# A change to a kernel

A Trainium2 kernel in Tile. Each change is traced through the code before it is run; then its result is given, and at the end why.

## The inputs

From the reference program:

~~~python
D_MODEL = 1024
BATCH = 1
SEQ = 512
DEPTH = 2
HEAD_DIM = 64
SB_HEADS = D_MODEL // HEAD_DIM
SW_Q_HEADS = D_MODEL // HEAD_DIM
SW_KV_HEADS = max(1, SW_Q_HEADS // 8)
SW_GROUP = SW_Q_HEADS // SW_KV_HEADS
SW_IN = (SW_Q_HEADS + 2 * SW_KV_HEADS) * HEAD_DIM
WINDOW = 128
BLOCK = 128
ROPE_THETA = 500000.0
ROT_DIM = HEAD_DIM // 4
D_FF = ((8 * D_MODEL // 3 + 255) // 256) * 256
N_MIXERS = 2
N_SB_LAYERS = (DEPTH + 1) // 2
N_SW_LAYERS = DEPTH // 2
EPS = 1e-6
DEPTH_2 = 1
CHUNK = 64
N_META = 16
N_PAD = CHUNK - N_META
SSD_EXPAND = 2
SSD_D_INNER = SSD_EXPAND * D_MODEL
SSD_HEAD_DIM = 64
SSD_N_HEADS = SSD_D_INNER // SSD_HEAD_DIM
SSD_N_GROUPS = 8
SSD_HEADS_PER_GROUP = SSD_N_HEADS // SSD_N_GROUPS
SSD_D_STATE = 128
SSD_CONV_W = 4
SSD_CONV_DIM = SSD_D_INNER + 2 * SSD_N_GROUPS * SSD_D_STATE
SC_WIDTH = D_MODEL
SC_CONV_W = 3
N_BRANCH = 2
PEER_HEADS = 8
PEER_N_KEYS = 128
PEER_N_EXPERTS = PEER_N_KEYS * PEER_N_KEYS
PEER_D_KEY = 256
PEER_TOPK = 16
def setup_inputs(seed=0):
    out = dict(first_inputs(seed))
    for name, value in second_inputs(seed + 1).items():
        if name != "x":
            out[name + "_2"] = value
    return out
def setup_inputs(seed=0):
    import zlib
    import numpy as np
    out = dict(_drawn_inputs(seed))
    spreads = {}
    factors = {'sw_q_gain': 7.105,
     'sw_k_gain': 7.379,
     'sw_sinks': 45.138,
     'ssd_conv_b_2': 5.909,
     'ssd_d_2': 16.78,
     'ssd_norm_2': 4.543,
     'ln_ffn_2': 3.38}
    for name, (base, spread) in spreads.items():
        noise = np.random.default_rng([zlib.crc32(name.encode()), seed]).standard_normal(out[name].shape)
        drawn = base * np.exp(spread * noise) if base else spread * noise
        out[name] = __import__('jax').numpy.asarray(drawn.astype(out[name].dtype))
    for name, factor in factors.items():
        out[name] = (out[name] * factor).astype(out[name].dtype)
    return out
~~~

## The kernel

This version passes the check below. Parts that the changes do not touch are left out, as marked.

~~~python
import math
from contextlib import ExitStack, contextmanager
import concourse.bass as bass
import numpy as np
import concourse.tile as tile
from concourse import mybir
F32 = mybir.dt.float32
F32R = mybir.dt.float32r
BF = mybir.dt.bfloat16
I32 = mybir.dt.int32
U32 = mybir.dt.uint32
AF = mybir.ActivationFunctionType
OP = mybir.AluOpType
# ... lines 14 to 17 left out
T = 512
# ... lines 19 to 22 left out
NM = 16
TM = T + NM
HM = TM // 2
def halves(a, like):
    return a.rearrange("p (a b) -> p a b", a=2) if len(like.shape) == 3 else a
class Kernel:
    def __init__(self, tc, ctx, ins, sections):
# ... lines 30 to 34 left out
        self.main = ctx.enter_context(tc.tile_pool(name="main", bufs=1))
        self.wp = ctx.enter_context(tc.tile_pool(name="wp", bufs=1))
        self.chunks = []
        for name, first, n in sections:
            for c in range(n):
                self.chunks.append((name, first + c))
        self.raw = {}
# ... lines 42 to 48 left out
        self.xm = [self.main.tile([128, TM], F32, name=f"x{k}", tag=f"x{k}") for k in range(KD)]
        self.x = [t[:, NM:] for t in self.xm]
        self.consts()
    def name(self, p):
        self.uid += 1
        return f"{p}_{self.uid}"
# ... lines 55 to 58 left out
    def consts(self):
        nc, m = self.nc, self.main
# ... lines 61 to 71 left out
        t = pool.tile([128, 1024], F32, name=f"raw{i}", tag="raw", bufs=3)
        src = self.ins[name]
        self.nc.sync.dma_start(t, src[c])
        self.raw[i] = t
    def conv_chunk(self):
# ... lines 77 to 80 left out
        if i < len(self.chunks):
            while self.n_dma <= min(i + self.RAW - 2, len(self.chunks) - 1):
                self.dma_chunk()
            hi = self.wp.tile([128, 1024], F32R, name=f"hi{i}", tag="hi", bufs=self.CV)
            lo = self.wp.tile([128, 1024], F32R, name=f"lo{i}", tag="lo", bufs=self.CV)
            self.nc.scalar.copy(hi, self.raw[i])
            self.cv[i] = (hi, lo)
        self.lower(i - 1)
        self.dma_chunk()
    def lower(self, i):
        if i in self.raw:
            hi, lo = self.cv[i]
            self.lo_engine.tensor_tensor(lo, self.raw.pop(i), hi.bitcast(F32), op=OP.subtract)
# ... lines 94 to 97 left out
    def take(self, name, n=1, ahead=True):
# ... lines 99 to 102 left out
        if o == 0:
            self.cv.pop(i - 2, None)
            if ahead:
                self.convert_ahead()
        hi, lo = self.cv[i]
        s = slice(o * 128, (o + n) * 128)
        return hi[:, s], lo[:, s]
    def mm3(self, out, a, b, start, stop):
        ah, al = a
        bh, bl = b
        mm = self.nc.tensor.matmul
        mm(out, ah, bh, start=start, stop=False)
        mm(out, ah, bl, start=False, stop=False)
        mm(out, al, bh, start=False, stop=stop)
    def split(self, pool, src, tag, bufs, n=T, lo_engine=None):
        hi = pool.tile([128, n], F32R, name=self.name("sh"), tag=tag + "h", bufs=bufs)
        lo = pool.tile([128, n], F32R, name=self.name("sl"), tag=tag + "l", bufs=bufs)
        self.nc.scalar.copy(hi, src)
        (lo_engine or self.nc.vector).tensor_tensor(lo, src, hi.bitcast(F32), op=OP.subtract)
        return hi, lo
    def norm_begin(self, gain, wide=False):
        self.xg = [None] * KD
        self.ngain = gain
        self.nacc = None
        self.wide = wide
    def norm_tile(self, k, squares=True):
        nc = self.nc
        n = TM if self.wide else T
        x = self.xm[k] if self.wide else self.x[k]
        g = self.ngain[:, k:k + 1]
        hi = self.main.tile([128, TM], F32R, name=self.name("xh"), tag=f"xh{k}")[:, :n]
        lo = self.main.tile([128, TM], F32R, name=self.name("xl"), tag=f"xl{k}")[:, :n]
        nc.scalar.activation(hi, x, AF.Copy, scale=g)
        nc.vector.scalar_tensor_tensor(lo, x, g, hi.bitcast(F32), op0=OP.mult, op1=OP.subtract)
        self.xg[k] = (hi, lo)
        if squares:
            self.norm_square(k, nc.gpsimd)
    def norm_square(self, k, engine):
        nc = self.nc
        n = TM if self.wide else T
        x = self.xm[k] if self.wide else self.x[k]
        first = self.nacc is None
        sq = self.main.tile([128, TM], F32, name=self.name("sq"), tag="nacc" if first else "sq", bufs=1 if first else 2)[:, :n]
        nc.scalar.activation(sq, x, AF.Square)
        if first:
            self.nacc = sq
        else:
            engine.tensor_tensor(self.nacc, self.nacc, sq, op=OP.add)
    def rsqrt_guess(self, ms, n, parts=128):
        nc = self.nc
        ln = self.main.tile([128, TM], F32, name=self.name("ln"), tag="sq", bufs=2)[:parts, :n]
        r0 = self.main.tile([128, TM], F32, name=self.name("r0"), tag="sq", bufs=2)[:parts, :n]
        self.table("natural_log_exp_and_others")
        nc.scalar.activation(halves(ln, ms), ms, AF.Ln, bias=self.eps[:parts])
        nc.scalar.activation(r0, ln, AF.Exp, scale=-0.5)
        return ln, r0
    def rsqrt_refine(self, pool, ms, n, tag, guess, bufs=1, parts=128):
        nc = self.nc
        ln, r0 = guess
        r = pool.tile([128, n], F32, name=self.name("r"), tag=tag, bufs=bufs)[:parts]
# ... lines 163 to 166 left out
    def rsqrt(self, pool, ms, n, tag, bufs=1, parts=128):
        return self.rsqrt_refine(pool, ms, n, tag, self.rsqrt_guess(ms, n, parts), bufs, parts)
    def norm_end(self, psum, tag, bufs=None):
        ms = psum.tile([128, T], F32, name=self.name("ms"), tag=tag, **({"bufs": bufs} if bufs else {}))
        self.nc.tensor.matmul(ms, self.ones, self.nacc, start=True, stop=True)
        self.rstd = self.rsqrt(self.main, ms, T, "rstd")
    def norm_end_in(self, ms):
        for i in range(2):
            self.nc.tensor.matmul(ms[:, i, :HM], self.ones, self.nacc[:, i * HM:i * HM + HM], start=True, stop=True)
        self.rstd = self.rsqrt(self.main, ms[:, :, :HM], TM, "rstd")
    def ffn(self, i, j, ahead, side=iter(()), late=False):
        nc, tc = self.nc, self.tc
        gu, dn = f"gu{i}{j}", f"dn{i}{j}"
        with tc.tile_pool(name=self.name("ffn"), bufs=1, reuse_waits="tile") as sb, \
                tc.tile_pool(name=self.name("ffnp"), bufs=2, space=PSUM, reuse_waits="tile") as ps:
            for half in range(2):
                act = []
                for f in range(FH):
                    pg = ps.tile([128, T], F32, name=self.name("pg"), tag="g")
                    pu = ps.tile([128, T], F32, name=self.name("pu"), tag="u")
                    for p in (pg, pu):
                        for k in range(KD):
                            self.mm3(p, self.take(gu), self.xg[k], k == 0, k == KD - 1)
                        if half == 0 and f == 0 and p is (pu if late else pg):
# ... lines 191 to 200 left out
                    act.append(self.split(sb, ru, f"act{f}", 1))
# ... lines 202 to 218 left out
class SB(Kernel):
    def consts(self):
        super().consts()
        nc, m = self.nc, self.main
        it = m.tile([128, TM], F32, name="it", tag="sq", bufs=2)[:, :128]
# ... lines 224 to 235 left out
        self.ntri = m.tile([128, 128], F32R, name="ntri")
        nc.vector.tensor_scalar(self.ntri, it, 0.0, -1.0, op0=OP.is_le, op1=OP.mult)
        self.nones = m.tile([128, 128], F32R, name="nones")
        nc.vector.tensor_scalar(self.nones, it, 0.0, -1.0, op0=OP.mult, op1=OP.add)
    def rstd_columns(self, ps, tag):
        nc = self.nc
        pc = ps.tile([128, 8], F32, name=self.name("pc"), tag=tag)
        for t in range(4):
            nc.tensor.matmul(pc[:, 2 * t:2 * t + 2], self.rstd[:, t * 128:(t + 1) * 128], self.e0,
                             start=True, stop=True)
        rcol = self.main.tile([128, 8], F32, name=self.name("rcol"), tag="rcol")
        nc.vector.tensor_copy(rcol, pc)
        return rcol
    ZOFF = (0, 512, 1024, 896)
    def sb_attention(self, ahead):
        nc, tc = self.nc, self.tc
        mm = nc.tensor.matmul
        with tc.tile_pool(name="sb", bufs=1, reuse_waits="tile") as sb, \
                tc.tile_pool(name="aps", bufs=1, space=PSUM, reuse_waits="tile") as ps:
# ... lines 255 to 266 stand in the diff
                        yield
                if held:
                    yield
# ... lines 270 to 278 stand in the diff
                    for to, src in ((rows, hi), (others, hi if j % 2 else lo)):
                        nc.sync.dma_start(both[to, e].bitcast(F32), src[rows].bitcast(F32))
                cur[j] = (both, lo)
                yield
            def vproj(c, banks=None):
                w = []
                def evac(u, p):
                    for e in range(2):
                        t = 2 * u + e
                        r = self.rcol[:, 2 * t:2 * t + 1]
                        to = vs[c, t] = sb.tile([128, 2, 4, 64], F32R, name=self.name("v"), tag=f"v{t}", bufs=2)
                        src = p[:, e * 256:e * 256 + 256].rearrange("p (a b d) -> p a b d", a=2, b=2)
                        nc.scalar.activation(to[:, :, 0::3], src, AF.Copy, scale=r)
                        for b in range(2):
# ... lines 293 to 299 stand in the diff
                        for e in range(2):
                            t = 2 * u + e
                            s = slice(t * 128, t * 128 + 128)
                            xh, xl = self.xg[k]
                            self.mm3(p[:, e * 256:e * 256 + 256], (xh[:, s], xl[:, s]), w[k],
                                     k == 0 and e == 0, k == KD - 1 and e == 1)
                        if k == 3:
                            if u:
                                self.convert_ahead()
                            yield
                    if banks is None:
                        evac(u, p)
                    yield
                if banks:
                    for u in range(2):
                        evac(u, banks[u])
                        yield
            PO = {}
# ... lines 318 to 324 stand in the diff
                        o = (d - 1) % 3 * 512
                        PO[d] = PO["z"][:, o:o + 512]
                for p in range(p0, p1):
                    self.mm3(PO[d], self.take("sbo"), (oh[p], ol[p]), p == 0, p == 7)
            Z, S, W, PV = {}, {}, {}, {}
            def cols(i):
# ... lines 331 to 341 stand in the diff
                mm(second, self.idb, self.mstrict2, start=False, stop=True)
                mm(z[:, 1024:1152], self.idb, self.mstrict, start=False, stop=True)
                zz = z[:, :1280]
                a = S[h] = sb.tile([128, 1280], F32, name=self.name("a"), tag="a", bufs=2)
                nc.scalar.activation(a, zz, AF.Abs)
                nc.scalar.activation(a, a, AF.Exp, scale=-1.0)
                nc.scalar.activation(a, a, AF.Ln, bias=1.0)
            def logs(h):
                a = S[h]
                nc.vector.scalar_tensor_tensor(a, Z[h][:, :1280], 0.0, a, op0=OP.max, op1=OP.add)
                sh = sb.tile([128, 1280], F32R, name=self.name("sh"), tag="sh", bufs=1)
# ... lines 353 to 369 stand in the diff
                    for n in range(2):
                        mm(z[:, c], self.ntri, S[h][0][n][:, c], start=False, stop=False, skip_group_check=True)
                    for n in range(2):
                        mm(z[:, c.start + 128:cols(i).stop], self.nones, S[h][i + 1][n], start=False, stop=n == 1,
                           skip_group_check=True)
                e = sb.tile([128, 1280], F32, name=self.name("e"), tag="a", bufs=2)
                nc.scalar.activation(e, z[:, :1280], AF.Exp)
                eh = sb.tile([128, 1280], F32R, name=self.name("eh"), tag="eh", bufs=1)
                nc.scalar.copy(eh, e)
                el = sb.tile([128, 1280], F32R, name=self.name("el"), tag="el", bufs=1)
                nc.gpsimd.tensor_tensor(el, e, eh.bitcast(F32), op=OP.subtract)
                W[h] = (eh, el)
            def values(h):
                p, odd = divmod(h, 2)
# ... lines 384 to 390 stand in the diff
                    for n in range(2):
                        mm(pv[:, i * 128:512], v, W[h][n][:, cols(i)], start=i == 0 and n == 0, stop=i == 3 and n == 1)
                nc.scalar.copy(oh[p][rows], pv[rows])
                lo = ol[p][rows]
                nc.vector.tensor_tensor(lo, pv[rows], oh[p][rows].bitcast(F32), op=OP.subtract)
                nc.vector.tensor_tensor(lo, pv[others], lo.bitcast(F32), op=OP.add)
            def filler():
                for n in SB_FILL:
                    yield from proj(n) if n < 16 else vproj(n - 16)
            first = three()
            at = [first[:, o:o + 512] for o in (0, 512, 1024)]
            q0, k0, v0, q1 = proj(0, None, True), proj(1, at[0], True), vproj(0, at[1:]), proj(2, three()[:, :512])
            for _ in range(2):
                next(q0)
            self.norm_end(ps, "pv")
            for _ in range(2):
                next(k0)
            self.rcol = self.rstd_columns(ps, "pv")
            next(q0)
# ... lines 410 to 418 left out
            parts = {"score": score, "logs": logs, "values": values, "cumsum": cumsum}
# ... lines 420 to 422 left out
            for s in range(18):
                for f, lag in SB_SLOT:
# ... lines 425 to 429 left out
                    elif 0 <= s - lag < 16:
                        parts[f]((s - lag) ^ 1)
# ... lines 432 to 437 left out
            for ds in ((0,), (1, 2, 3), (4, 5), (6,), (7,)):
# ... lines 439 to 441 left out
                for d in ds:
                    nc.vector.scalar_tensor_tensor(self.x[d], PO[d], 1.0, self.x[d], op0=OP.mult, op1=OP.add)
# ... lines 444 to 450 left out
def blocks(w, order):
    K, M = w.shape
# ... lines 453 to 464 left out
def sb_sections():
    out = [("sbqk", 0, 2), ("sbv", 0, 2), ("sbqk", 2, 1)]
    q = 3
    for n in SB_FILL:
        if n < 16:
            out.append(("sbqk", q, 1))
            q += 1
        else:
            out.append(("sbv", 2 * (n - 16), 2))
# ... lines 474 to 489 left out
def shape_constants():
# ... lines 491 to 503 left out
    parts = {"perm": perm, "blk64": blk, "m0": m0, "m1": m1, "freq": freq[:, None], "sgn": sgn[:, None]}
    at, cols = {}, []
    n = 0
    for name, v in parts.items():
        at[name] = slice(n, n + v.shape[1])
        n += v.shape[1]
        cols.append(v.astype(np.float32))
    return np.ascontiguousarray(np.concatenate(cols, 1)), at
class SW(SB):
    def rope_tables(self, sb):
# ... lines 514 to 529 left out
        for bits in (5, 13, 21, 29):
            c = math.floor(rest * 2 ** bits) / 2.0 ** bits
            cs.append(c)
            rest -= c
        cs.append(rest)
# ... lines 535 to 555 left out
    def sw_attention(self, ahead):
        nc, tc = self.nc, self.tc
        mm = nc.tensor.matmul
        with tc.tile_pool(name="sw", bufs=1, reuse_waits="tile") as sb:
# ... lines 560 to 564 left out
            with tc.tile_pool(name="swps", bufs=1, space=PSUM, reuse_waits="tile") as ps:
                st = {}
                def bank(tag, n=T, bufs=1):
                    return ps.tile([128, n], F32, name=self.name(tag), tag=tag, bufs=bufs)
                def proj(j):
                    p = bank("pj", bufs=2)
# ... lines 571 to 579 left out
                    if j != 1:
                        sq = sb.tile([128, T], F32, name=self.name("sq"), tag="qsq", bufs=2)
                        nc.scalar.activation(sq, q, AF.Square)
                        st["sq", j] = sq
                    yield
                def normed(j):
                    if not 0 <= j < 10:
                        return
                    ms = st["ms", j] = bank("mp")
                    mm(ms, self.c("blk64"), st["sq", j], start=True, stop=True)
# ... lines 590 to 612 left out
                def rope_end(j):
# ... lines 614 to 622 left out
                    hi, lo = self.split(sb, q, "qr", 1, lo_engine=nc.gpsimd)
                    both = sb.tile([128, 2, T], F32R, name=self.name("qb"), tag="qb", bufs=2)
                    for e in range(2):
                        rows = slice(64 * e, 64 * e + 64)
                        move(both[rows, e], hi[rows])
                        move(both[64 - 64 * e:128 - 64 * e, e], lo[rows])
                    st["r", j] = both
                def spread_keys():
                    st["kd"] = []
                    for g in range(2):
                        kh, kl = (sb.tile([128, T], F32R, name=f"k{n}{g}") for n in "hl")
                        own, other = slice(64 * g, 64 * g + 64), slice(64 - 64 * g, 128 - 64 * g)
                        k = st["r", 0][own]
                        nc.scalar.copy(kh[own], k)
                        nc.vector.tensor_tensor(kl[own], k, kh[own].bitcast(F32), op=OP.subtract)
                        move(kh[other], kh[own])
                        move(kl[other], kl[own])
                        st["kd"].append((kh, kl))
                def value_tokens():
                    p = bank("mp")
# ... lines 643 to 645 left out
                    nc.scalar.copy(vt, p)
                    st["vt"] = vt
                def score(h):
# ... lines 649 to 651 left out
                    z = [bank("sca"), bank("scb")]
                    both, (kh, kl) = st["r", j], st["kd"][h // 8]
                    for n in range(4):
                        k0 = max(n - 1, 0) * 128
                        t, k = slice(n * 128, n * 128 + 128), slice(k0, k0 + 256)
                        out = z[n // 2][:, n % 2 * 256:n % 2 * 256 + 256]
                        mm(out, both[:, h % 2, t], kl[:, k], start=True, stop=False)
                        mm(out, both[:, h % 2, t], kh[:, k], start=False, stop=True)
# ... lines 660 to 670 left out
                def scales(h):
# ... lines 672 to 676 left out
                    for n in range(4):
                        c = slice(0, 256 if n else 128)
                        nc.vector.tensor_scalar(s[:, n, c], s[:, n, c], den[:, n:n + 1], None, op0=OP.mult)
                def weights(h):
# ... lines 681 to 683 left out
                    pt = [bank("pta"), bank("ptb")]
# ... lines 685 to 689 left out
                    nc.scalar.copy(w[:, :512], pt[0])
                    nc.scalar.copy(w[:, 512:], pt[1][:, :384])
                    st["w", h] = w
                def values(h):
# ... lines 694 to 696 left out
                    if not odd:
                        st["o"] = bank("o")
                    g = h // 8
                    rows = slice(64 * odd, 64 * odd + 64)
                    o, w, vt = st["o"], st["w", h], st["vt"]
                    for t in (0, 2, 1, 3):
                        c = slice(t * 128, min(t * 128 + 256, 512))
                        mm(o[rows, c], vt[:, t * 128 + 64 * g:t * 128 + 64 * g + 64], w[:, 2 * t * 128:min(2 * t * 128 + 256, 896)],
# ... lines 705 to 707 left out
                PO = {}
                def out_part(d, p0, p1):
                    if d not in PO:
                        if d in (3, 4):
                            PO[d] = bank("sca" if d == 3 else "scb")
                        else:
                            PO[d] = bank("mp") if d in (2, 7) else bank("pj", bufs=2)
                    for p in range(p0, p1):
                        self.mm3(PO[d], self.take("swo"), (oh[p], ol[p]), p == 0, p == 7)
# ... lines 717 to 755 left out
                for ds in SW_LAST:
# ... lines 757 to 759 left out
                    for d in ds:
                        nc.vector.scalar_tensor_tensor(self.x[d], PO[d], 1.0, self.x[d], op0=OP.mult, op1=OP.add)
                        ahead(d)
    def split2(self, pool, src, name):
        hi = pool.tile([128, T], F32R, name=name + "h")
        lo = pool.tile([128, T], F32R, name=name + "l")
        self.nc.scalar.copy(hi, src)
        self.nc.vector.tensor_tensor(lo, src, hi.bitcast(F32), op=OP.subtract)
        return hi, lo
    def sw_setup(self, pool):
        a, self.at = shape_constants()
        self.cst = pool.tile([128, a.shape[1]], F32, name="cst")
# ... lines 772 to 785 left out
NG = 8
COLS = {}
_n = 0
for _name, _w in (("gains", 48), ("ln_mix", 8), ("ln_ffn", 8), ("convw", 128), ("convb", 32), ("d", 16), ("normg", 16),
                  ("scw", 24), ("qkg", 2)):
    COLS[_name] = slice(_n, _n + _w)
    _n += _w
NCOLS = _n
STARTS = (0, 16, 144, 272, 400)
ENDS = (16, 144, 272, 400, 528)
PLAN = [
    [("scores",), ("rows",), ("means",)],
# ... lines 798 to 813 left out
def merged(main, filler):
    for n in main:
# ... lines 816 to 821 left out
class Mix(SW):
    def load_cols(self):
        self.cols = self.main.tile([128, NCOLS], F32, name="cols")
        self.nc.sync.dma_start(self.cols, self.ins["cols"])
    def col(self, name, i=None, n=1):
        c = self.cols[:, COLS[name]]
        return c if i is None else c[:, i:i + n]
    def mix(self, ahead):
        nc, tc = self.nc, self.tc
        mm = nc.tensor.matmul
        v = nc.vector
        with ExitStack() as ctx:
            sb = ctx.enter_context(tc.tile_pool(name="mix", bufs=1, reuse_waits="tile"))
            ps = ctx.enter_context(tc.tile_pool(name="mixps", bufs=1, space=PSUM, reuse_waits="tile"))
            def tile(tag, n, bufs=1, dt=F32):
                return sb.tile([128, n], dt, name=self.name(tag), tag=tag, bufs=bufs)
            def wide():
                return ps.tile([128, 2, 512], F32, name=self.name("pj"), tag="pj", bufs=2)
            def bank(tag="m", bufs=3):
                return ps.tile([128, T], F32, name=self.name(tag), tag=tag, bufs=bufs)
# ... lines 842 to 845 left out
            def project(section, is_wide, evac):
                p = wide()
                for k in range(KD):
# ... lines 849 to 851 left out
                    if is_wide:
                        for i in range(2):
                            s = slice(i * HM, i * HM + HM)
# ... lines 855 to 857 left out
                    if k == 3:
                        while late:
                            late.pop(0)()
# ... lines 861 to 869 left out
            ah = sb.tile([128, TM], F32R, name="ah")
            al = sb.tile([128, TM], F32R, name="al")
# ... lines 872 to 878 left out
            with ExitStack() as ssd_ctx:
                ss = ssd_ctx.enter_context(tc.tile_pool(name="ssd", bufs=1, reuse_waits="tile"))
                def stile(tag, n, bufs=1, dt=F32, parts=128):
                    return ss.tile([parts, n], dt, name=self.name(tag), tag=tag, bufs=bufs)
# ... lines 883 to 891 left out
                xpad = [stile(f"xpad{i}", TM + 3) for i in range(2)]
# ... lines 893 to 895 left out
                def proj_group(g):
                    G[g] = {}
                    def conv(which, ct, bufs):
                        def evac(p):
                            t = xpad[ct % 2]
                            scaled(t[:, 3:], p, True)
                            c = stile("x" + which, TM, bufs)
                            w = self.col("convw", 4 * ct, 4)
                            nc.scalar.activation(c, t[:, 3:], AF.Identity, scale=w[:, 3:4], bias=self.col("convb", ct))
                            def taps():
                                for k in range(3):
                                    v.scalar_tensor_tensor(c, t[:, 2 - k:TM + 2 - k], w[:, 2 - k:3 - k], c,
                                                           op0=OP.mult, op1=OP.add)
                                G[g][which] = c
                            late.append(taps)
# ... lines 911 to 923 left out
                def out_group(g):
                    for d in range(0, KD, 2):
# ... lines 926 to 930 left out
                        if g == 0:
                            nc.scalar.copy(out, po)
# ... lines 933 to 935 left out
                def scan(g):
                    d = G[g]
                    B, C, X, Z = d["b"], d["c"], (d["0"], d["1"]), (d["z0"], d["z1"])
                    M, CS, Y, post_in = {}, {}, {}, []
                    xdt, xde, S = {}, {}, {}
                    bt, cb = stile("bt", T), stile("cb", T)
                    def rows_of_b():
                        m = bank()
# ... lines 944 to 946 left out
                        nc.scalar.copy(bt[:NM, :128], m[:NM, :128])
                        nc.scalar.copy(bt[:, 128:], m[:, 128:])
                    def scores():
                        m = bank()
                        for c in range(1, 5):
                            t = slice(STARTS[c], ENDS[c])
                            mm(m[:, c * 128 - 128:c * 128], B[:, t], C[:, t], start=True, stop=True)
                        nc.scalar.copy(cb, m)
                    def steps_of(c, q, r):
                        return dcol[:r, c, q, 4 * g:4 * g + 4][:, :, None].to_broadcast([r, 4, 64])
                    def rows_of_x(*cs):
                        m = bank()
# ... lines 959 to 972 left out
                    def states(*cs):
                        m = bank()
                        for j, c in enumerate(cs):
                            r = ENDS[c] - STARTS[c]
                            mm(m[:, j * 256:j * 256 + 256], bt[:r, c * 128:c * 128 + 128], xde[c], start=True, stop=True)
                        for j, c in enumerate(cs):
                            new = stile(f"st{c}", 256)
                            src = m[:, j * 256:j * 256 + 256]
                            if c == 0:
                                nc.scalar.copy(new, src)
                            else:
                                old = S[c].rearrange("p (h q) -> p h q", h=4)
# ... lines 985 to 987 left out
                            S[c + 1] = new
                    def decay(r):
                        h = 4 * g + r
                        m = bank()
                        for i, a in enumerate((ah, al)):
                            mm(m, sel[:, h:h + 1].to_broadcast([128, 128]), a[:, NM:], start=i == 0, stop=i == 1)
# ... lines 994 to 996 left out
                        rows = slice(64 * odd, 64 * odd + 64)
                        nc.scalar.activation(CS[i][rows], m[rows], AF.Exp)
                        q = stile("M", T, 2)
                        for c in range(1, 5):
                            s = slice(c * 128 - 128, c * 128)
                            v.scalar_tensor_tensor(q[:, s], m[:, s], dcol[:, c, 2, h:h + 1], smask,
                                                   op0=OP.subtract, op1=OP.min)
# ... lines 1004 to 1008 left out
                    def product(r):
                        i, odd = divmod(r, 2)
                        if not odd:
                            Y[i] = bank("y", 1)
                        rows = slice(64 * odd, 64 * odd + 64)
                        hs = slice(64 * r, 64 * r + 64)
                        for c in range(1, 5):
                            out = Y[i][rows, c * 128 - 128:c * 128]
                            s = slice(c * 128 - 128, c * 128)
                            mm(out, xdt[c][:, hs], M[r][:, s], start=True, stop=True)
                    def earlier(i):
                        m = bank()
                        for c in range(1, 5):
                            s = slice(c * 128 - 128, c * 128)
                            mm(m[:, s], S[c][:, 128 * i:128 * i + 128], C[:, STARTS[c]:ENDS[c]], start=True, stop=True)
                        v.tensor_tensor(CS[i], CS[i], m, op=OP.mult)
                    def post(i):
# ... lines 1026 to 1029 left out
                        sq = self.main.tile([128, TM], F32, name=self.name("sq"), tag="sq", bufs=2)[:, :T]
                        nc.scalar.activation(sq, y, AF.Square)
                        post_in.append((y, sq))
# ... lines 1033 to 1039 left out
                    parts = {"rows": rows_of_b, "scores": scores, "x": rows_of_x, "states": states, "decay": decay,
# ... lines 1041 to 1043 left out
                    for step in PLAN:
                        for f, *args in step:
                            parts[f](*args)
# ... lines 1047 to 1052 left out
                def square_means(g):
                    m = G[g]["ms"] = bank()
                    for i in range(2):
                        mm(m, ones256, G[g]["post"][i][1], start=i == 0, stop=i == 1)
                    G[g]["guess"] = self.rsqrt_guess(m, T)
                def normed(g):
# ... lines 1059 to 1064 left out
                    for i in range(2):
                        y = d["post"][i][0]
                        hi = stile(f"yyh{i}", T, dt=F32R)
                        lo = stile(f"yyl{i}", T, dt=F32R)
                        nc.scalar.copy(hi, y)
                        nc.gpsimd.tensor_tensor(lo, y, hi.bitcast(F32), op=OP.subtract)
                        d["y"].append((hi, lo))
# ... lines 1072 to 1074 left out
                steps = self.scan_steps(wide, bank, ah[:32], al[:32], dcol, elb, ones1)
# ... lines 1076 to 1080 left out
                while late:
                    late.pop(0)()
# ... lines 1083 to 1087 left out
                for g in range(NG):
                    parts = [proj_group(g + 1) if g + 1 < NG else take_n(sc_gen, 12)]
                    if g:
                        parts.append(out_group(g - 1))
                    merged(scan(g), chain(*parts))
# ... lines 1093 to 1099 left out
            sb = ctx.enter_context(tc.tile_pool(name="mix2", bufs=1, reuse_waits="tile"))
            self.sc_tile = lambda tag, n: tile("sc" + tag, n, 1)
            for i in range(3, KD):
                ysc3.append((tile(f"yscH{i}", T, dt=F32R), tile(f"yscL{i}", T, dt=F32R)))
            for _ in sc_gen:
                pass
            while late:
                late.pop(0)()
            self.lo_engine = v
            mg = []
            for d in range(KD):
                gates = []
                for i in range(2):
                    def evac(p):
# ... lines 1114 to 1116 left out
                        gates.append(t)
                    for _ in project("scg", False, evac):
                        pass
                po = bank()
# ... lines 1121 to 1125 left out
                mg.append(self.split(sb, gates[0], f"mg{d}", 1))
            self.table_now = None
            for d in range(KD):
                po = bank()
# ... lines 1130 to 1133 left out
    def scan_steps(self, wide, bank, ah, al, dcol, elb, ones1):
        nc, tc = self.nc, self.tc
        mm, v = nc.tensor.matmul, nc.vector
        with tc.tile_pool(name="dts", bufs=1, reuse_waits="tile") as ds:
# ... lines 1138 to 1144 left out
            new = lambda n: ds.tile([32, TM], F32, name=n)
# ... lines 1146 to 1151 left out
            nc.scalar.copy(wh, wd)
            v.tensor_tensor(wl, wd, wh.bitcast(F32), op=OP.subtract)
            self.norm_end_in(ms)
            p = [bank() for _ in range(2)]
            for k in range(KD):
                xh, xl = self.xg[k]
                for i in range(2):
                    s = slice(i * HM, i * HM + HM)
                    self.mm3(p[i][:32, :HM], (wh[:, k], wl[:, k]), (xh[:, s], xl[:, s]), k == 0, k == KD - 1)
            yield
            for i in range(2):
                s = slice(i * HM, i * HM + HM)
# ... lines 1164 to 1174 left out
            nc.scalar.copy(ah, ac)
            yield
            v.tensor_tensor(al, ac, ah.bitcast(F32), op=OP.subtract)
# ... lines 1178 to 1185 left out
            m = bank()
# ... lines 1187 to 1192 left out
            m = bank()
            mm(m[:, :160], ones1[:32], ed.rearrange("p a b -> p (a b)"), start=True, stop=True)
            v.tensor_copy(elb, m[:, :160].rearrange("p (a b) -> p a b", a=5))
    def short_conv(self, project, scaled, late, ysc):
# ... lines 1197 to 1199 left out
        for i in range(KD):
            t = {}
            def keep(name, w):
                def evac(p):
                    t[name] = self.sc_tile(name, TM if w else T)
# ... lines 1205 to 1214 left out
            def finish(p):
                keep("b", False)(p)
                v.tensor_tensor(a, a, t["b"], op=OP.mult)
                hi, lo = ysc[i]
# ... lines 1219 to 1249 left out
def pack_cols(norm_gains, ln_mix, ln_ffn, conv_w, conv_b, d_skip, normg, sc_w, qg, kg):
# ... lines 1251 to 1254 left out
    parts = [tiles(norm_gains, 1), tiles(ln_mix, 1), tiles(ln_ffn, 1), tiles(conv_w, 4), tiles(conv_b, 1),
# ... lines 1256 to 1261 left out
TD = T - G0
ROWS = 5
NH = 16
class Peer(Mix):
    def peer(self, out):
        nc, tc = self.nc, self.tc
        mm = nc.tensor.matmul
        v = nc.vector
        with ExitStack() as ctx:
# ... lines 1271 to 1273 left out
            keep = ctx.enter_context(tc.tile_pool(name="peer", bufs=1, reuse_waits="tile"))
# ... lines 1275 to 1278 left out
            rows = keep.tile([128, 128], U32, name="rows")
# ... lines 1280 to 1286 left out
            def bank(tag):
                return ps.tile([128, T], F32, name=self.name(tag), tag=tag, bufs=3)
# ... lines 1289 to 1311 left out
            def key_scores(m, q):
# ... lines 1313 to 1318 left out
                for t in range(4):
                    waiting.append((sv[t][:, m], si[t][:, m], s[:, t * 128:t * 128 + 128], 128))
            def some_top16(n):
                top16([waiting.pop(0) for _ in range(min(n, len(waiting)))])
# ... lines 1323 to 1328 left out
            def turn(k, first):
# ... lines 1330 to 1355 left out
            for k in range(KD):
                hi = self.main.tile([128, TM], F32R, name=self.name("xh"), tag=f"xh{k}")[:, :TD]
                lo = self.main.tile([128, TM], F32R, name=self.name("xl"), tag=f"xl{k}")[:, :TD]
# ... lines 1359 to 1363 left out
            def experts():
                held = []
# ... lines 1366 to 1475 left out
            def gates():
                route.close()
                late["hp"] = ctx.enter_context(tc.tile_pool(name="stay", bufs=1, reuse_waits="tile"))
                with tc.tile_pool(name="gates", bufs=2, reuse_waits="tile") as gp:
# ... lines 1480 to 1555 left out
            def second_phase():
# ... lines 1557 to 1561 left out
                late["bp"] = self.more = ctx.enter_context(tc.tile_pool(name="phaseb", bufs=4, reuse_waits="tile"))
# ... lines 1563 to 1595 left out
            def prepare(n):
# ... lines 1597 to 1602 left out
                hi = bp.tile([128, TD], F32R, name=self.name("ah"), tag="ah", bufs=3)
                lo = bp.tile([128, TD], F32R, name=self.name("al"), tag="al", bufs=3)
# ... lines 1605 to 1647 left out
            def finished(t, parts):
                ms = fin.tile([128, 6], F32, name=self.name("ms"), tag="ms", bufs=2)
                sq = [self.main.tile([128, TM], F32, name=self.name("sqf"), tag=f"xl{2 * t + i}")[:, :T] for i in range(2)]
# ... lines 1651 to 1688 left out
def pack_peer(w_q, keys, u, vv):
# ... lines 1690 to 1694 left out
    pv = np.ascontiguousarray(np.asarray(vv).reshape(128, 128, 1024).transpose(1, 0, 2))
# ... lines 1696 to 1704 left out
def body(tc, ins, out):
    with ExitStack() as ctx:
# ... lines 1707 to 1733 left out
        with tc.tile_pool(name="sws", bufs=1, reuse_waits="tile") as sws:
            k.sw_setup(sws)
            with tc.tile_pool(name="ropes", bufs=1, reuse_waits="tile") as ropes:
# ... lines 1737 to 1762 left out
    arrays, aps = {}, {}
# ... lines 1764 to 1766 left out
        aps[n] = nc.dram_tensor(f"in_{n}_dram", v.shape, mybir.dt.from_np(v.dtype), kind="ExternalInput").ap()
# ... lines 1768 to 1772 left out
~~~

## The check

Each version is built for the chip and then run in the instruction-level simulator with its race detector on. The run must end, and the outputs must be finite and agree with the reference within bounds. A version can fail by a data race, a semaphore race, a deadlock, NaN or inf, wrong values, a read of memory that it has not written, or a refusal by the build. The simulator fills memory that was never written with NaN and refuses most reads of bytes that still belong to an earlier tile. Tile gives a tile its slot at its first write; tiles of one tag take their slots in the order in which the code first writes them, while other ready work may be reordered; a deadlock over slots is found when the kernel is built.

## Change 1, to the kernel above

~~~diff
--- before.py
+++ after.py
@@ -255,12 +255,20 @@
             vs = {}
             oh, ol = [None] * 8, [None] * 8
             cur = {}
-            def bank(tag):
+            kz = [[sb.tile([128, T], F32R, name=f"kz{i}{e}") for e in range(2)] for i in range(2)]
+            for i in range(2):
+                for e in range(2):
+                    others = slice(64 - 64 * e, 128 - 64 * e)
+                    nc.gpsimd.tensor_scalar(kz[i][e][others], self.x[0][others], 0.0, None, op0=OP.mult)
+            free, turn = ["pj", "pv"], [0]
+            def bank():
+                turn[0] += 1
+                tag = free[turn[0] % len(free)]
                 return ps.tile([128, T], F32, name=self.name(tag), tag=tag)
             def three():
                 return ps.tile([128, 1536], F32, name=self.name("z"), tag="z", bufs=2)
             def proj(j, p=None, held=False):
-                p = bank("pj") if p is None else p
+                p = bank() if p is None else p
                 for k in range(KD):
                     self.mm3(p, self.take("sbqk"), self.xg[k], k == 0, k == KD - 1)
                     if k == 3:
@@ -270,9 +278,14 @@
                 q = self.main.tile([128, TM], F32, name=self.name("q"), tag="sq", bufs=2)[:, :T]
                 nc.vector.scalar_tensor_tensor(q, p, 1.0 if j % 2 else 0.125, self.rstd, op0=OP.mult, op1=OP.mult)
                 hi = sb.tile([128, T], F32R, name=self.name("qh"), tag="qh", bufs=1)
-                lo = sb.tile([128, T], F32R, name=self.name("ql"), tag="kl" if j % 2 else "ql", bufs=1 + j % 2)
-                nc.scalar.copy(hi, q)
-                nc.vector.tensor_tensor(lo, q, hi.bitcast(F32), op=OP.subtract)
+                if j % 2:
+                    lo = kz[j // 2 % 2]
+                    for e in range(2):
+                        rows = slice(64 * e, 64 * e + 64)
+                        nc.vector.tensor_tensor(lo[e][rows], q[rows], hi[rows].bitcast(F32), op=OP.subtract)
+                else:
+                    lo = self.main.tile([128, TM], F32R, name=self.name("ql"), tag="sq", bufs=2)[:, :T]
+                    nc.vector.tensor_tensor(lo, q, hi.bitcast(F32), op=OP.subtract)
                 both = sb.tile([128, 2, T], F32R, name=self.name("qb"), tag="kb" if j % 2 else "qb", bufs=2)
                 for e in range(2):
                     rows, others = slice(64 * e, 64 * e + 64), slice(64 - 64 * e, 128 - 64 * e)
@@ -293,7 +306,7 @@
                             nc.vector.scalar_tensor_tensor(to[:, :, 1 + b], src[:, :, b], r,
                                                            to[:, :, 3 * b].bitcast(F32), op0=OP.mult, op1=OP.subtract)
                 for u in range(2):
-                    p = bank("pj") if banks is None else banks[u]
+                    p = bank() if banks is None else banks[u]
                     for k in range(KD):
                         if u == 0:
                             w.append(self.take("sbv", 2, ahead=k < 4))
@@ -318,7 +331,12 @@
             def out_part(d, p0, p1):
                 if d not in PO:
                     if d in (0, 6, 7):
-                        PO[d] = bank("pv" if d == 7 else "pj")
+                        if d == 6:
+                            free[:] = [PO["held"], free[0]]
+                            turn[0] = 1
+                        PO[d] = bank()
+                        if d == 0:
+                            PO["held"] = free.pop(turn[0] % 2)
                     else:
                         if d in (1, 4):
                             PO["z"] = three()
@@ -331,11 +349,10 @@
                 return slice(self.ZOFF[i], self.ZOFF[i] + 512 - 128 * i)
             def score(h):
                 z = Z[h] = three()
-                rows = slice((h % 2) * 64, (h % 2) * 64 + 64)
                 (qs, _), (ks, kl) = cur[h // 2 * 2], cur[h // 2 * 2 + 1]
                 for i in range(4):
                     s, t = slice(i * 128, i * 128 + 128), slice(i * 128, 512)
-                    mm(z[:, cols(i)], kl[rows, s], qs[rows, h % 2, t], start=i < 3, stop=False)
+                    mm(z[:, cols(i)], kl[h % 2][:, s], qs[:, h % 2, t], start=i < 3, stop=False)
                     mm(z[:, cols(i)], ks[:, h % 2, s], qs[:, h % 2, t], start=False, stop=False)
                 mm(z[:, :128], self.idb, self.mstrict, start=False, stop=True)
                 second = z[:, 512:1024].rearrange("p (a b) -> p a b", b=128)[:, 0::3]
@@ -353,17 +370,17 @@
                 nc.vector.tensor_copy(sh, a)
                 sl = sb.tile([128, 1280], F32R, name=self.name("sl"), tag="sl", bufs=1)
                 nc.vector.tensor_tensor(sl, a, sh.bitcast(F32), op=OP.subtract)
-                u = sb.tile([128, 640], F32, name=self.name("u"), tag="u", bufs=1)
-                add = nc.gpsimd.tensor_tensor
-                nc.gpsimd.tensor_copy(u[:, :128], a[:, 1024:1152])
-                add(u[:, 128:256], a[:, 1152:1280], a[:, 896:1024], op=OP.add)
-                nc.gpsimd.tensor_copy(u[:, 256:384], a[:, 512:640])
-                add(u[:, 384:640], a[:, 640:896], u[:, :256], op=OP.add)
-                uh = sb.tile([128, 640], F32R, name=self.name("uh"), tag="uh", bufs=1)
-                nc.vector.tensor_copy(uh, u)
-                ul = sb.tile([128, 640], F32R, name=self.name("ul"), tag="ul", bufs=1)
-                add(ul, u, uh.bitcast(F32), op=OP.subtract)
-                S[h] = (sh, sl), (uh[:, 256:640], ul[:, 256:640]), (uh[:, :256], ul[:, :256]), (sh[:, 896:1024], sl[:, 896:1024])
+                add = nc.vector.tensor_tensor
+                add(a[:, 1152:1280], a[:, 1152:1280], a[:, 896:1024], op=OP.add)
+                add(a[:, 640:896], a[:, 640:896], a[:, 1024:1280], op=OP.add)
+                parts = []
+                for c, uh in ((slice(512, 896), self.main.tile([128, TM], F32R, name=self.name("uh"), tag="nacc")[:, :384]),
+                              (slice(1024, 1280), sb.tile([128, 256], F32R, name=self.name("uh"), tag="uh", bufs=1))):
+                    nc.vector.tensor_copy(uh, a[:, c])
+                    ul = sb.tile([128, uh.shape[1]], F32R, name=self.name("ul"), tag=f"ul{len(parts)}", bufs=1)
+                    nc.gpsimd.tensor_tensor(ul, a[:, c], uh.bitcast(F32), op=OP.subtract)
+                    parts.append((uh, ul))
+                S[h] = (sh, sl), *parts, (sh[:, 896:1024], sl[:, 896:1024])
             def cumsum(h):
                 z = Z[h]
                 for i, c in enumerate((slice(0, 512), slice(512, 1024), slice(1024, 1280))):
@@ -384,7 +401,7 @@
                 if h ^ 1 not in PV:
                     oh[p] = sb.tile([128, T], F32R, name=f"oh{p}")
                     ol[p] = sb.tile([128, T], F32R, name=f"ol{p}")
-                pv = PV[h] = bank("pv")
+                pv = PV[h] = bank()
                 rows, others = slice(64 * odd, 64 * odd + 64), slice(64 - 64 * odd, 128 - 64 * odd)
                 for i in range(4):
                     v = vs[h // 4, i][:, p % 2, 2 * odd:2 * odd + 2].rearrange("p a b -> p (a b)")
~~~

### Trace

1. The diff, hunk by hunk.
   - Hunk 1: adds four resident `kz` tiles [128, 512] F32R in `sb`, each zeroed on its `others` half by GpSimd. `bank(tag)` becomes `bank()`, which alternates over `free = ["pj", "pv"]`. `proj` calls `bank()`.
   - Hunk 2: in `proj`, odd `j` writes the low part into `kz[j // 2 % 2]`, and even `j` writes it into a `main` tile of tag `sq`. The tags `kl` and `ql` go, and so does `nc.scalar.copy(hi, q)`.
   - Hunk 3: `vproj` uses `bank()`.
   - Hunk 4: `out_part` takes banks from `free` and removes or restores the held one.
   - Hunk 5: `score` uses the zero-padded `kl[h % 2]` over 128 partitions.
   - Hunk 6: `logs` forms its sums in place in `a`, puts `uh` in tag `nacc` of `main` and in tag `uh` of `sb`, and adds `ul0` and `ul1`.
   - Hunk 7: `values` uses `bank()`.

2. `kz` zeros. `tensor_scalar(kz[i][e][others], self.x[0][others], 0.0, None, op0=OP.mult)` reads SBUF and writes SBUF, so GpSimd is legal here. For e=0, `others` is partitions 64 to 127, and the later subtract fills `rows` 0 to 63. For e=1 the halves swap. Every partition of each `kz` therefore has a writer, and finite `x` gives zeros. This closes on `others = slice(64 - 64 * e, 128 - 64 * e)`.

3. First bank handed out. `turn` starts at [0]. `bank()` runs `turn[0] += 1` and then `tag = free[turn[0] % len(free)]`. The first call has turn 1, and 1 % 2 = 1, so the tag is "pv". The removed call was `bank("pj")`. Which caller comes first? `q0 = proj(0, None, True)` is a generator with `p` None. `k0` gets `at[0]`, `vproj(0, at[1:])` gets banks, and `proj(2, three()[:, :512])` gets a slice. The first `bank()` therefore runs at the first `next(q0)`, and q0 accumulates in "pv".

4. Who else uses "pv" while q0 holds it? By hand:
   - First `next(q0)`: matmuls k=0..3 write the pv tile, then the generator yields at `if k == 3`.
   - Second `next(q0)`: k=4..7, then it yields at `if held`. The tile is full and nothing has read it.
   - `self.norm_end(ps, "pv")`: `ms = psum.tile(..., tag=tag)` with no `bufs`, so the pool's `bufs=1` applies. Its first write is `matmul(ms, self.ones, self.nacc, ...)`, and it needs the one slot of "pv".
   - That slot comes free only after q0's last accessor, `scalar_tensor_tensor(q, p, ..., self.rstd, ...)`, which runs at the third `next(q0)`.

5. Can that last accessor run before `ms` gets its slot? It reads `self.rstd`, which `norm_end` sets by `self.rstd = self.rsqrt(self.main, ms, T, "rstd")`, and that reads `ms`. So `ms` waits for q0's tile, q0's tile waits for the read of `p`, that read waits for `rstd`, and `rstd` waits for `ms`. The cycle lies in data dependencies and a single slot, so reordering ready work cannot open it. `rstd_columns(ps, "pv")` would queue behind the same slot. In the old code q0 stood in "pj", so no such cycle existed. This is a deadlock over slots.

6. The `hi` tile in `proj`. `hi = sb.tile(..., tag="qh", bufs=1)` remains, and `nc.scalar.copy(hi, q)` is removed. The new lines write `lo[e][rows]` or `lo`, and both read `hi...bitcast(F32)`. The following `dma_start(both[to, e]..., src[rows]...)` reads `hi` as well. The nine old lines and fourteen new ones are all printed, and none of them writes `hi`. Every projection therefore reads a tile that was never written. This is a second certain fault, of kind G.

7. Low part for even `j`. Tag `sq` of `main` has two slots, with q in one and `lo` in the other. The next tile of that tag waits until q and `lo` have been read, and their readers need no further `sq` tile. It closes without a cycle.

8. `out_part` banks. At d=0 `bank()` increments `turn`, and `free.pop(turn[0] % 2)` removes that same index, so the held tag leaves the list and `values` uses the other one. At d=6 `free[:] = [held, other]` and `turn[0] = 1`, so the call gives turn 2, index 0, which is the held tag. d=7 gives index 1. The indices agree with the intent.

9. `score` operands. `kl[h % 2][:, s]` spans 128 partitions, as does `qs[:, h % 2, t]`. The q side carries hi on `rows` and lo on `others`, and the zeroed half of `kl` cancels the lo part. This equals the old half-array product. `kz` alternates over two pairs, so the subtract for pair j+4 waits for the scores of pair j, as the two `kl` slots did.

10. `logs`. The vector copy and subtract into `sh` and `sl` read `a` before the in-place adds. Columns 1152:1280 gain 896:1024, then 640:896 gain 1024:1280. The slices 512:896 (384 columns) and 1024:1280 (256) match the old `u[256:640]` and `u[:256]`. The old `u[:, 256:384]` copied 512:640, which stays unchanged here. The values agree. `uh` in tag `nacc` follows `norm_end`'s read of the accumulator, so that slot frees once the norm is done.

11. Weighing. Two faults hold on every schedule: the slot cycle on "pv" (steps 3 to 5) and the unwritten `hi` (step 6). The cycle is found when the kernel is built. The unwritten read is met in the simulator, unless the builder itself rejects a tile that has no writer, and the printed lines do not show that; the Trainium skill does not say. The forecast is that the build stops first on the deadlock between q0's "pv" tile and `norm_end`'s `ms`, with the missing write of `hi` as the second candidate.

Verdict before the run: it deadlocks (chance of passing: 2 in 100).

### Result

The version deadlocked.

~~~text
DeadlockException: Deadlock detected!
Tile raw71_2591 (needed by I-2592, InstDMACopy from kernel.py::74) is waiting for a slot of tag 'raw' of pool 'wp' (bufs=3); all of that tag's slots are held by raw68_2454, raw69_2493, raw70_2550.
Tile ms_206_2576 (needed by I-2577, InstMatmult from kernel.py::171) is waiting for a slot of tag 'pv' of pool 'aps' (bufs=1); all of that tag's slots are held by pv_205_2545.
If the tiles on a line above must be live at the same time, raise bufs= for their tag or give some of them another tag.
  line 1786, in kernel: with tile.TileContext(nc) as tc:
~~~

## Trying a fix

Steps 3 to 5 found it: `ms_206_2576`, the `norm_end` tile, waits for tag 'pv' (bufs=1), held by `pv_205_2545`, q0's bank. The `raw71_2591` line is likely backed-up work. `turn` must start so that q0 gets "pj". Step 6's missing write of `hi` needs restoring too.

~~~diff
--- before.py
+++ after.py
@@ -261,5 +261,5 @@
                     others = slice(64 - 64 * e, 128 - 64 * e)
                     nc.gpsimd.tensor_scalar(kz[i][e][others], self.x[0][others], 0.0, None, op0=OP.mult)
-            free, turn = ["pj", "pv"], [0]
+            free, turn = ["pj", "pv"], [1]
             def bank():
                 turn[0] += 1
@@ -279,4 +279,5 @@
                 nc.vector.scalar_tensor_tensor(q, p, 1.0 if j % 2 else 0.125, self.rstd, op0=OP.mult, op1=OP.mult)
                 hi = sb.tile([128, T], F32R, name=self.name("qh"), tag="qh", bufs=1)
+                nc.scalar.copy(hi, q)
                 if j % 2:
                     lo = kz[j // 2 % 2]
~~~

The first `bank()` now has turn 2, index 0, so q0 stands in "pj" and `norm_end` and `rstd_columns` find "pv" free. The copy gives `hi` its writer before the subtracts and DMAs read it. The remaining risk is the left-out schedule: `kz` is written in place, so each score must precede its pair's overwrite in the code, and the alternation now has the opposite parity. A pass is the likelier outcome. Chance of passing: 86 in 100.

The patched version passed the check.

The pass confirms both edits together; neither was run alone, so the message ties only the `turn` edit to the deadlock, and the patched version was not run on a chip. The patch cures the fault for the check: it adds no order and keeps the alternation, giving up only the removal of `nc.scalar.copy(hi, q)`. The `raw71_2591` reading stays a guess.

## Why change 1 failed

The deciding rule is that a tile cannot take a slot until the holder's last access is done, so a held tile must not share a one-slot tag with a tile that is first written after it and that its own last reader depends on. It comes from the check's slot rule. Before the change, `bank("pj")` kept q0 apart from `norm_end(ps, "pv")`.

The restored copy answers a second rule, which the message does not reach: a tile must be written before it is read.

On a chip. The build stops while the instructions are being ordered, so no program exists and nothing reaches a chip.

The trace in hindsight. Steps 3 to 5 decided it. One clause of step 6 is false: it says that none of the nine old lines writes `hi`, but one of them is `nc.scalar.copy(hi, q)`, which step 1 lists as removed. The step's conclusion stands. Step 7 also asks too much in one clause: with two slots of tag `sq`, the next tile needs only one of them free, so it need not wait until both q and `lo` have been read. Its finding of no cycle stands.

Recounted: hunk 2 has nine old and fourteen new lines, context included; none of the new ones writes `hi`, which is what step 6 needs. That second fault is in the failing version and gone from the patched version. Its own effect is not run, since the build stopped first, so the doubt in step 11 about how it would be met stays open.

The patched version keeps the `kz`, `out_part` and `logs` changes, so the check found no fault in the places closed by steps 2 and 7 to 10.

To carry over. When fixed PSUM tags become a rotating choice, work out which tag the first call gets, and check that no tile held across a yield shares a one-slot tag with a tile that is first written later and that its own reader depends on.
